# A change to a kernel

A Trainium2 kernel in Tile. Each change is traced through the code before it is run; then its result is given, and at the end why.

## The inputs

From the reference program:

~~~python
D_MODEL = 2048
BATCH = 1
SEQ = 256
DEPTH = 1
RET_HEADS = 4
RET_HEAD_DIM = 256
RET_WIDTH = RET_HEADS * RET_HEAD_DIM
RET_CHUNK = 128
RET_ROPE_THETA = 10000.0
MOBA_HEADS = 8
MOBA_HEAD_DIM = 128
MOBA_WIDTH = MOBA_HEADS * MOBA_HEAD_DIM
MOBA_BLOCK = 256
MOBA_TOPK = 3
MOBA_Q_CHUNK = 64
ROPE_THETA = 500000.0
ROT_DIM = MOBA_HEAD_DIM // 4
D_FF = 5632
CONV_WIDTH = 3
EPS = 1e-6
IN_SIZES = (RET_WIDTH, RET_WIDTH, RET_WIDTH, RET_WIDTH,
            MOBA_WIDTH, MOBA_WIDTH, MOBA_WIDTH,
            D_MODEL, D_MODEL)
IN_TOTAL = sum(IN_SIZES)
kernel_name = "hybrid_retention_moba_convffn"
_drawn_inputs = setup_inputs
def setup_inputs(seed: int = 0) -> dict:
    key = jax.random.key(seed)
    ks = jax.random.split(key, 14)
    f32 = jnp.float32
    def normal(k, shape, scale):
        return jax.random.normal(k, shape, f32) * scale
    def gain(k, shape):
        return 1.0 + 0.05 * jax.random.normal(k, shape, f32)
    return {
        "x": jax.random.normal(ks[0], (BATCH, SEQ, D_MODEL), f32),
        "attn_norm_w": gain(ks[1], (DEPTH, D_MODEL)),
        "w_in": normal(ks[2], (DEPTH, D_MODEL, IN_TOTAL), D_MODEL ** -0.5),
        "ret_norm_w": gain(ks[3], (DEPTH, RET_WIDTH)),
        "w_ret_up": normal(ks[4], (DEPTH, RET_WIDTH, D_MODEL), RET_WIDTH ** -0.5),
        "w_moba_up": normal(ks[5], (DEPTH, MOBA_WIDTH, D_MODEL), MOBA_WIDTH ** -0.5),
        "w_out": normal(ks[6], (DEPTH, D_MODEL, D_MODEL), D_MODEL ** -0.5),
        "ffn_norm_w": gain(ks[7], (DEPTH, D_MODEL)),
        "w_ffn_up": normal(ks[8], (DEPTH, D_MODEL, 2 * D_FF), D_MODEL ** -0.5),
        "conv_w": normal(ks[9], (DEPTH, CONV_WIDTH, 2 * D_FF), CONV_WIDTH ** -0.5),
        "conv_b": normal(ks[10], (DEPTH, 2 * D_FF), 0.01),
        "w_ffn_down": normal(ks[11], (DEPTH, D_FF, D_MODEL), D_FF ** -0.5),
        "final_norm_w": gain(ks[12], (D_MODEL,)),
    }
def setup_inputs(seed=0):
    import zlib
    import numpy as np
    out = dict(_drawn_inputs(seed))
    spreads = {}
    factors = {'ret_norm_w': 3.491, 'conv_b': 8.0}
    for name, (base, spread) in spreads.items():
        noise = np.random.default_rng([zlib.crc32(name.encode()), seed]).standard_normal(out[name].shape)
        drawn = base * np.exp(spread * noise) if base else spread * noise
        out[name] = __import__('jax').numpy.asarray(drawn.astype(out[name].dtype))
    for name, factor in factors.items():
        out[name] = (out[name] * factor).astype(out[name].dtype)
    return out
~~~

## The kernel

This version passes the check below. Parts that the changes do not touch are left out, as marked.

~~~python
import functools
from contextlib import ExitStack
import numpy as np
import concourse.bass as bass
import concourse.tile as tile
from concourse import mybir
from concourse._compat import with_exitstack
F32 = mybir.dt.float32
F32R = mybir.dt.float32r
AF = mybir.ActivationFunctionType
OP = mybir.AluOpType
AX = mybir.AxisListType
PSUM = bass.MemoryType.PSUM
P = 128
S = 256
NT = S // P
D = 2048
KD = D // P
RH, RD = 4, 256
MH, MD = 8, 128
DFF = 5632
NFB = DFF // P
CW = 512
EPS = 1e-6
MASKED = -1e30
V_ATTN, V_RET, V_FFN, V_CONV = 0, 16, 24, 40
NVEC = V_CONV + 4 * 2 * NFB
RAW_BUFS, PART_BUFS = 5, 4
def pieces_in():
    rw, mw = RH * RD, MH * MD
    rq, rk, rv, rg = 0, rw, 2 * rw, 3 * rw
    mq = 4 * rw
    mk, mv = mq + mw, mq + 2 * mw
    gr = mq + 3 * mw
    gm = gr + D
    out = []
    for hg in range(2):
        for hp in range(2):
            h = 4 * hg + 2 * hp
            out.append(("mqk", h, [(b + MD * x, MD) for x in (h, h + 1) for b in (mk, mq)]))
            if hp == 0:
                out.append(("mv", hg, [(mv + CW * hg, CW)]))
    for hg in range(2):
        vg = [("rv", hg, [(rv + CW * hg, CW)]), ("rg", hg, [(rg + CW * hg, CW)])]
        qk = [("rqk", h, [(rk + RD * h, RD), (rq + RD * h, RD)]) for h in (2 * hg, 2 * hg + 1)]
        out += qk + vg if hg else vg + qk
    gates = [(("gr", c, [(gr + CW * c, CW)]), ("gm", c, [(gm + CW * c, CW)])) for c in range(D // CW)]
    return out, gates
def plan():
    first, gates = pieces_in()
    groups = [(k, n, "w_in", cols, D) for k, n, cols in first]
    for c in range(D // CW):
        for k, n, cols in gates[c]:
            groups.append((k, n, "w_in", cols, D))
        groups.append(("um", c, "w_moba_up", [(CW * c, CW)], MH * MD))
        groups.append(("ur", c, "w_ret_up", [(CW * c, CW)], RH * RD))
    for c in range(D // CW):
        groups.append(("wo", c, "w_out", [(CW * c, CW)], D))
    for f in range(0, NFB, 2):
        cols = [(b + P * x, P) for x in (f, f + 1) for b in (0, DFF)]
        groups.append(("up", f, "w_ffn_up", cols, D))
    for c in range(D // CW):
        groups.append(("dn", c, "w_ffn_down", [(CW * c, CW)], DFF))
    return groups
SEVEN = ((3, 4, 6, 7, 8, 10, 11, 12, 14, 15, 16, 18, 19), (1, 2, 3, 4, 6, 7, 8, 10, 11, 12, 14, 15, 16))
SEVEN_K = ((0, 1, 2, 3, 4, 5, 6, 7, 8, 9, 10, 11, 12), (4, 5, 8, 9, 11, 12, 10, 0, 1, 2, 3, 6, 7))
IN_PLACE = (3, 6, 10, 14, 18, 23, 32, 36)
SUMS_IN_UP = (6, 10, 12, 14, 18, 20, 22, 24, 28, 32, 36, 38, 40)
SUMS_FROM = {1: (1, "xb2"), 2: (2, "xb1"), 3: (3, "xb1"), 4: (4, "q1"), 5: (5, "q1"), 6: (6, "ua"), 8: (7, "wa"),
             10: (8, "xb1"), 11: (9, "xb1"), 12: (10, "xb2"), 13: (11, "ua"), 15: (12, "wa"), 27: (0, "q1"), 28: (1, "q1"),
             30: (2, "ua"), 31: (3, "wa"), 33: (6, "xb2"), 35: (7, "ua")}
RELOADS, WEIGHTS_AT = (13, 16, 34, 36), 15
PAD = 8
SEVEN_GATES, SEVEN_OUT = ((4, 5, 6),) + ((0, 1, 3, 4, 6),) * 2 + ((0, 1, 2, 4, 5, 6),), ((3, 4, 5), (1, 2, 4))
GATES_AT, SUMS_AT_ONCE = 56, (4, 12, 15, 18, 24, 27, 30, 36, 40, 51, 57, 60)
SUMS_IN_GATES = (0, 9, 33)
MADE_NEAR = {25: (19, 21)}
PREPARED_AT = (5, 19, 23, 27, 31, 33, 35, 38, 40, 43, 46, 51)
PREPARED_IN = "p01p01p01p10"
def paired(first, where, n):
    rest = list(range(len(where), n))
    out = []
    for i in range(n):
        k = where.index(i) if i in where else rest.pop(0)
        out.append((i in where, [(g, k) for g in first]))
    return out
def middle():
    out = []
    for c in range(D // CW):
        out += paired([("gr", c), ("gm", c)], SEVEN_GATES[c], KD // 2)
        for g in (("um", c), ("ur", c)):
            out += [(False, [(g, k), (g, k + 1)]) for k in (0, 2)]
    for p in range(2):
        out += paired([("wo", 2 * p), ("wo", 2 * p + 1)], SEVEN_OUT[p], KD // 2)
    return out
def down():
    out = []
    for p, where in enumerate(SEVEN):
        c = 2 * p
        rest = list(range(len(where), NFB // 4 * 2))
        for i in range(NFB // 2):
            if p == 1 and i == NFB // 2 - 4:
                for d in (c, c + 1):
                    out += [(False, [(rest[j], d), (rest[j + 1], d)]) for j in (0, 2)]
                break
            k = SEVEN_K[p][where.index(i)] if i in where else rest.pop(0)
            out.append((i in where, [(k, c), (k, c + 1)]))
    return out
@with_exitstack
def block(ctx: ExitStack, tc: tile.TileContext, a):
    nc = tc.nc
    groups = plan()
    sb = ctx.enter_context(tc.tile_pool(name="sb", bufs=1))
    rp = ctx.enter_context(tc.tile_pool(name="rp", bufs=1, side="right"))
    wp = ctx.enter_context(tc.tile_pool(name="wp", bufs=1))
    wq = ctx.enter_context(tc.tile_pool(name="wq", bufs=1))
    ps = ctx.enter_context(tc.tile_pool(name="ps", bufs=1, space=PSUM))
    banks = ExitStack()
    spare = {"att": banks.enter_context(tc.tile_pool(name="psa", bufs=1, space=PSUM))}
    px = ctx.enter_context(tc.tile_pool(name="px", bufs=1))
    left, right = ExitStack(), ExitStack()
    dr = ctx.enter_context(tc.tile_pool(name="dr", bufs=1, space=bass.MemoryType.DRAM))
    above = ExitStack()
    ctx.enter_context(tc.manual_schedule())
    def pool(stack, name, side="left"):
        return stack.enter_context(tc.tile_pool(name=name, bufs=1, side=side))
    rt = pool(above, "rt", "right")
    def f32(ap):
        return ap.bitcast(F32)
    raws, parts = {}, {}
    wts = a["wts"]
    n_halves = wts.shape[0]
    at_half, order = {}, []
    for kind, n, _, _, rows in groups:
        at_half[kind, n] = sum(r for *_, r in groups[:len(at_half)]) // 256
    for kind, n, _, _, rows in groups:
        if kind == "gr" and n == 0:
            order += [at_half[g] + k for _, two in middle() for g, k in two]
        if kind == "up" or len(order) < at_half["gr", 0]:
            order += range(at_half[kind, n], at_half[kind, n] + rows // 256)
    order += [at_half["dn", c] + k for _, two in down() for k, c in two]
    down_at = n_halves // 2 - NFB
    ready = [GATES_AT + i for i, (seven, two) in enumerate(middle())
             if seven and i not in SUMS_AT_ONCE and i not in MADE_NEAR]
    near = {2 * (GATES_AT + i): i for i in MADE_NEAR}
    assert len(ready) == len(PREPARED_AT)
    ready += [down_at + i for i, (seven, _) in enumerate(down()) if seven and i not in IN_PLACE]
    ready = {2 * i: j for j, i in enumerate(ready)}
    in_gates = sorted(list(near) + [n for n, j in ready.items() if j < len(PREPARED_AT)])
    first_out = in_gates.index(min(n for n in in_gates if n >= 2 * (GATES_AT + 48)))
    differences = dr.tile([len(ready), P, 4 * CW], F32, name="differences")
    sums_kept = dr.tile([len(SUMS_IN_UP), P, 2 * CW], F32, name="sums_kept")
    def flat(tile):
        return tile.rearrange("p a b -> p (a b)")
    def make_ready(j, b, waits):
        n = next(n for n, i in ready.items() if i == j)
        def fetch():
            for h in range(2):
                nc.sync.dma_start(flat(b[:, 2 * h:2 * h + 2, :]), wts[order[n + h]])
        steps = [
            fetch,
            lambda: nc.vector.tensor_sub(b[:, 1:4:2, :], twice(b[:, 3, :]), b[:, 1:3, :]),
            lambda: nc.vector.tensor_sub(b[:, 2, :], b[:, 2, :], b[:, 1, :]),
            lambda: nc.vector.tensor_sub(b[:, 0, :], b[:, 0, :], b[:, 2, :]),
            lambda: nc.sync.dma_start(differences[j], flat(b))]
        for step, wait in zip(steps, waits + (0,)):
            step()
            for _ in range(wait):
                yield
    def spans(n):
        step = CW if n < 1 else 2 * CW
        return [slice(c, c + step) for c in range(0, 2 * CW, step)]
    def load(n, *some):
        if n < n_halves:
            if n not in raws:
                raws[n] = rp.tile([P, 2 * CW], F32, name="raw", bufs=RAW_BUFS)
            if n - 1 in ready:
                nc.sync.dma_start(raws[n][:, :CW], wts[order[n], :, :CW])
                nc.sync.dma_start(raws[n][:, CW:], differences[ready[n - 1], :, 3 * CW:])
                return
            for w in some or spans(n):
                nc.sync.dma_start(raws[n][:, w], wts[order[n], :, w])
    got = []
    def get_gate(u):
        if u < len(in_gates):
            if u == 0:
                got.extend(two_of(rt.tile([P, 2, 3, CW], F32, name="got", tag="p", bufs=1)))
            if in_gates[u] not in near:
                nc.sync.dma_start(flat(got[u % 2]), differences[ready[in_gates[u]], :, :3 * CW])
    def make_near(n, step):
        full, b22 = got[in_gates.index(n) % 2], big["tt"][in_gates.index(n) % 2]
        if step == 0:
            nc.sync.dma_start(flat(full[:, 0:2, :]), wts[order[n]])
            nc.sync.dma_start(full[:, 2, :], wts[order[n + 1], :, :CW])
            nc.sync.dma_start(b22, wts[order[n + 1], :, CW:])
        else:
            nc.vector.tensor_sub(full[:, 1, :], b22, full[:, 1, :])
            nc.vector.tensor_sub(full[:, 2, :], full[:, 2, :], full[:, 1, :])
            nc.vector.tensor_sub(full[:, 0, :], full[:, 0, :], full[:, 2, :])
    def split_gate(n, th, tl):
        u = in_gates.index(n)
        full = got[u % 2]
        if isinstance(th, list):
            for i in range(3):
                split2(th[i], tl[i], full[:, i, :])
        else:
            split2(th, tl, full)
        if u + 2 != first_out + 1:
            get_gate(u + 2)
    def part(n, *some):
        if n < n_halves:
            if n not in parts:
                parts[n] = [wp.tile([P, 2 * CW], F32R, name=x, bufs=PART_BUFS) for x in ("whi", "wlo")]
            for w in some or spans(n):
                split2(parts[n][0][:, w], parts[n][1][:, w], raws[n][:, w])
            if not some or some[0] == spans(n)[-1]:
                raws.pop(n)
                load(n + RAW_BUFS)
    def split2(hi, lo, full, scale=None):
        if scale is None:
            nc.scalar.activation(hi, full, AF.Copy)
            nc.vector.tensor_sub(lo, full, f32(hi))
        else:
            nc.scalar.activation(hi, full, AF.Copy, scale=scale)
            nc.vector.scalar_tensor_tensor(lo, full, scale, f32(hi), op0=OP.mult, op1=OP.subtract)
    stream, between = [], []
    def mm(out, a, b, to=between, **kw):
        to.append(lambda: nc.tensor.matmul(out, a, b, **kw))
    def mm3(out, ah, al, bh, bl, start, stop, **kw):
        mm(out, ah, bh, start=start, stop=False, **kw)
        mm(out, ah, bl, start=False, stop=False, **kw)
        mm(out, al, bh, start=False, stop=stop, **kw)
    def all3(products):
        for bank, edges, ah, al, bh, bl in products:
            for x in (ah, al):
                begin, end = edges(1)
                mm(bank, x, bh, start=begin, stop=end, to=stream)
        for bank, edges, ah, al, bh, bl in products:
            begin, end = edges(1)
            mm(bank, ah, bl, start=begin, stop=end, to=stream)
    def flip(out, full):
        between.append(lambda: nc.tensor.transpose(out, full, ident))
    def issue():
        middle = len(stream) // 2
        for one_mm in stream[:middle] + between + stream[middle:]:
            one_mm()
        stream.clear()
        between.clear()
    def att(name):
        return spare["att"].tile([P, 512], F32, name=name, tag="att", bufs=4)
    def first_pair():
        return ps.tile([P, 2, 512], F32, name="acc", bufs=2)
    def second_pair():
        if "up" not in spare:
            banks.close()
            spare.pop("att")
            spare["up"] = banks.enter_context(tc.tile_pool(name="psu", bufs=1, space=PSUM))
        return spare["up"].tile([P, 2, 512], F32, name="acc2", bufs=2)
    def pair(ap):
        return ap.rearrange("p (a t) -> p a t", a=2)
    def twice(ap):
        return ap[:, None, :].to_broadcast([ap.shape[0], 2, ap.shape[1]])
    def rsqrt(name, ss, n):
        nt = ss.shape[1]
        ms = sb.tile([P, nt], F32, name=name + "ms", bufs=2)
        nc.vector.tensor_scalar(ms, ss, 1.0 / n, EPS, op0=OP.mult, op1=OP.add)
        r = sb.tile([P, nt], F32, name=name, bufs=2)
        nc.gpsimd.tensor_tensor(r, ms, mhalf[:, :nt], op=OP.pow)
        return r
    def across(r):
        t = att("across")
        for j in range(NT):
            mm(t[:, j * P:(j + 1) * P], r[:, j:j + 1].to_broadcast([P, P]), ident, start=True, stop=True)
        return t[:, :S]
    tasks = []
    def spawn(task, *args, after=0):
        def stages():
            for _ in range(after):
                yield
            rest = task(*args)
            if rest is not None:
                yield from rest
        tasks.append(stages())
    def run_tasks():
        for g in list(tasks):
            try:
                next(g)
            except StopIteration:
                tasks.remove(g)
    sb.tile([P, PAD], F32, name="pad")
    vec = sb.tile([P, NVEC], F32, name="vec")
    ident = sb.tile([P, P], F32, name="ident")
    early = sb.tile([P, 1], F32, name="early")
    nc.gpsimd.memset(early, 1.0)
    mhalf = sb.tile([P, NT], F32, name="mhalf")
    nc.gpsimd.memset(mhalf, -0.5)
    xtiles = []
    for i, n in enumerate((4, 4, 2, 6)):
        x = px.tile([P, n, 2, S], F32R, name=f"xb{i}", bufs=1)
# ... lines 300 to 302 left out
    ot = {k: px.tile([P, 8, S], F32R, name="ot" + k) for k in ("rh", "rl", "mh", "ml")}
# ... lines 304 to 310 left out
    def load_x(k, n=4):
        if k % 8 == 0:
            x = big["xt"][k // 8] = wq.tile([P, 2, D // 2], F32, name="xt", tag=f"q{k // 8}", bufs=1)
            for i in range(2):
                xts[k // 4 + i] = x[:, i, :].rearrange("p (k t) -> p k t", t=S)
        nc.sync.dma_start(xts[k // 4][:, k % 4:k % 4 + n, :], a["xT"][:, k:k + n, :])
    def part_x(k):
        for j in range(k, min(k + 2, KD)):
            split2(xh[j], xl[j], xts[j // 4][:, j % 4, :], vec[:, V_ATTN + j:V_ATTN + j + 1])
            if k == 0:
                part(0, spans(0)[j])
    def setup():
        cst = {}
        def fetch(*names):
            for name in names:
                p = a[name].shape[0]
                cst[name] = p0.tile([p, a[name].shape[1]], F32, name=name)
                nc.sync.dma_start(cst[name], a[name])
        for _ in range(3):
            yield
        sums = p0.tile([P, NT, 2], F32, name="sums")
        rows = []
        def fetch_rows():
            i = len(rows)
            rows.append(big["xt"][i // 2][:, i % 2, :])
            nc.sync.dma_start(rows[i], xrows[:, i // 2, (i % 2) * D // 2:(i % 2 + 1) * D // 2])
        def square(i):
            nc.scalar.activation(rows[i], rows[i], AF.Square, accum_out=sums[:, i // 2, i % 2:i % 2 + 1])
# ... lines 339 to 351 left out
        k1["mask"] = p1.tile([P, P], F32, name="maskf")
# ... lines 353 to 355 left out
        ss = p0.tile([P, NT], F32, name="ss")
# ... lines 357 to 361 left out
        for name, p in (("rcos", P), ("mcos", P), ("msin", 32)):
            k1[name] = p1.tile([p, S], F32, name=name + "r")
            nc.vector.tensor_mul(k1[name], cst[name], b[:p])
        k1["rsin"] = p1.tile([P, 2, S], F32, name="rsinr")
# ... lines 366 to 368 left out
        k1["decay"] = p1.tile([P, RH, S], F32, name="decay")
        nc.sync.dma_start(k1["decay"], a["decay"])
        nc.sync.dma_start(vec[:, V_RET:], a["vec"][:, V_RET:])
    def keep_v(fulls, vh, vl):
        for t, full in enumerate(fulls):
            split2(vh[:, t], vl[:, t], full.rearrange("p (h d) -> p h d", h=vh.shape[2]), k1["r1"][:, t:t + 1])
    swap16 = [(i + 16) % 32 for i in range(32)]
    def summed(acc, name):
        full = p1.tile([P, 2, S], F32, name=name, tag="full", bufs=2)
        nc.scalar.activation(full, acc[:, :, S:], AF.Copy)
        nc.vector.tensor_add(full, acc[:, :, :S], full)
        return full
    def moba(full, h):
        sw = p1.tile([32, 2, S], F32, name="sw", tag="tmp", bufs=2)
# ... lines 383 to 387 left out
        both = p1.tile([P, 2, 2, S], F32R, name="mkq", tag="kq", bufs=4)
# ... lines 389 to 395 left out
        st = p1.tile([P, 3, 2], F32, name="st", bufs=2)
        pe = p1.tile([P, 384], F32, name="pe", bufs=2)
# ... lines 398 to 407 left out
        ri = p1.tile([P, 2], F32, name="ri", bufs=2)
# ... lines 409 to 417 left out
        th = p1.tile([P, 384], F32R, name="th", bufs=2)
        tl = p1.tile([P, 384], F32R, name="tl", bufs=2)
# ... lines 420 to 428 left out
    def retention(fulls, h):
        hv = slice((h % 2) * RD, (h % 2 + 1) * RD)
        hs, ls = [], []
        for full in fulls:
            b = p1.tile([P, 2, S], F32, name="rb", tag="tmp", bufs=2)
# ... lines 434 to 438 left out
        for full in fulls:
            both = p1.tile([P, 2, 2, S], F32R, name="rkq", tag="kq", bufs=4)
# ... lines 441 to 451 left out
        full = p1.tile([P, 384], F32, name="sd", tag="pe", bufs=2)
        nc.vector.tensor_mul(full[:, :S], s[:, :S], k1["decay"][:, h, :])
        rest = p1.tile([P, 2, P], F32, name="rest", bufs=1)
# ... lines 455 to 457 left out
        th = p1.tile([P, 384], F32R, name="rth", tag="th", bufs=2)
        tl = p1.tile([P, 384], F32R, name="rtl", tag="tl", bufs=2)
# ... lines 460 to 469 left out
        ss = p1.tile([P, NT], F32, name="rss", bufs=2)
        on = p1.tile([P, NT, RD], F32, name="on", **({"tag": "full", "bufs": 2} if h == 3 else {"bufs": 1}))
# ... lines 472 to 493 left out
    def renew_x():
        x = px.tile([P, 6, 2, S], F32R, name="xb3", bufs=1)
        for j in range(3):
            xtiles[5 + j] = x[:, 2 * j:2 * j + 2]
        for k in range(10, KD):
            xb[k] = xtiles[k // 2][:, k % 2]
            xh[k], xl[k] = xb[k][:, 0, :], xb[k][:, 1, :]
    def flips(full, two, c, gates):
# ... lines 502 to 507 left out
        for b in range(2):
            k = 4 * c + 2 * b
            if gates:
                if len(big["mh"]) == c:
                    for x, tag in zip("hl", (("mgh2", "mgl2"), ("room", "g4"))[c - 2]):
                        big["m" + x].append(big["pm"].tile([P, 4, S], F32R, name=f"mg{x}{c}", tag=tag, bufs=1))
# ... lines 514 to 518 left out
    def x2_half(pool_x, tag):
        return pool_x.tile([P, NT, 2 * CW], F32, name="x2", tag=tag, bufs=1)
    def x2_of(c, n=1):
        return big["x2"][c // 2][:, :, c % 2 * CW:(c % 2 + n) * CW]
    def squares(c):
        x2 = x2_of(c)
        for t in range(NT):
            nc.scalar.activation(big["junk"], x2[:, t, :], AF.Square, accum_out=big["ss2"][:, t, c:c + 1])
    def second_norm():
        ss = sb.tile([P, NT], F32, name="ss2t")
        nc.vector.reduce_sum(ss, big["ss2"], axis=AX.X)
        r = rsqrt("r2", ss, D)
        yield
        b = across(r)
        yield
        big["r2b"] = sb.tile([P, S], F32, name="r2b")
        nc.vector.tensor_copy(big["r2b"], b)
    def ffn_slot(f):
        if f < 8:
            return ot["rh"][:, f, :], ot["rl"][:, f, :]
        if f < 16:
            return ot["mh"][:, f - 8, :], ot["ml"][:, f - 8, :]
        return big["gh"][:, f - 16, :], big["gl"][:, f - 16, :]
# ... lines 542 to 561 left out
    def finish(acc, t, more):
        c, half = D // CW - 1, CW // 2
        x3, v3 = [x[:, t, :] for x in big["x2"]], slice(CW, 2 * CW)
        ms = sb.tile([P, 3], F32, name="r3ms", bufs=2)
        r = sb.tile([P, 1], F32, name="r3", bufs=2)
# ... lines 567 to 588 left out
        for h, b, e in ((0, 3, 4), (1, 0, 2), (1, 2, 3), (1, 3, 4)):
            v = x3[h][:, b * half:e * half]
            if (h, b) == (1, 3):
                nc.vector.scalar_tensor_tensor(v, v, r, wf[:, half:], op0=OP.mult, op1=OP.mult)
            elif t == 0 and (h, b) == (1, 0):
                nc.scalar.activation(v, v, AF.Copy, scale=r)
            else:
# ... lines 596 to 598 left out
    def by_k(*tiles):
        return [[x[:, k, :] for k in range(x.shape[1])] for x in tiles]
    def opened(kind, n):
        if kind in ("mv", "rv"):
            if kind == "mv":
                now[kind, n] = [ot["m" + x][:, 4 * n:4 * n + 4, :].rearrange("p h (t d) -> p t h d", t=NT) for x in "hl"]
            else:
                now[kind, n] = [ot["r" + x][:, 4 * n:4 * n + 4, :].rearrange("p (h t) d -> p t h d", t=NT) for x in "hl"]
        elif kind == "rg":
            now[kind, n] = p1.tile([P, NT, CW], F32, name="gate", bufs=1)
        if kind == "rv" and n == 1:
            right.close()
            big["pg"] = pool(right, "pg", "right")
        return xh, xl
    def gated(c):
        return [big[pg].tile([P, NT, CW], F32, name=name, bufs=1) for pg, name in (
            ("pg" if c % 2 == 0 else "pg2", f"sr{c % 2}"), ("pg", "sm"))]
    def middle_pool():
        assert not tasks, len(tasks)
        left.close()
        pm = big["pm"] = pool(left, "pm")
        big["pg2"] = pool(right, "pg2", "right")
        for x in "hl":
            big["m" + x] = [pm.tile([P, 4, S], F32R, name=f"mg{x}{c}") for c in range(2)]
        big["room"] = two_of(pm.tile([P, 2, CW], F32, name="room"))
        big["tt"] = two_of(pm.tile([P, 2, CW], F32, name="tt"))
        big["th"], big["tl"] = (pm.tile([P, 3, CW], F32R, name="t" + x) for x in "hl")
    def closed(kind, n, acc, more):
        if kind in ("mv", "rv"):
            if kind == "mv":
                both = p1.tile([P, NT, CW], F32, name="vfull", tag="gate", bufs=1)
                fulls = [both[:, t, :] for t in range(NT)]
            else:
                fulls = [p1.tile([P, CW], F32, name="vfull", tag="full", bufs=2) for _ in range(NT)]
            for t, full in enumerate(fulls):
                nc.scalar.activation(full, acc[:, t, :], AF.Copy)
            spawn(keep_v, fulls, *now[kind, n], after=0 if kind == "rv" else 1 if n else 3)
        elif kind == "rg":
            for t in range(NT):
                nc.scalar.activation(now[kind, n][:, t, :], acc[:, t, :], AF.Silu, scale=k1["r1"][:, t:t + 1])
        elif kind == "mqk":
            for x, t in enumerate((acc, more)):
                spawn(moba, summed(t, "mfull"), n + x, after=5 + x if n == 0 else 2 * x)
        elif kind == "rqk":
            spawn(retention, [summed(t, "rfull") for t in (acc, more)], n)
        elif kind == "up":
            if n == 0:
                assert not tasks, len(tasks)
                left.close()
                right.close()
                above.close()
                pf = big["pf"] = pool(left, "pf")
                big["gh"], big["gl"] = (pf.tile([P, NFB - 16, S], F32R, name="g" + x) for x in "hl")
                big["s4"] = pf.tile([P, 2, 4, P], F32R, name="made", tag="wa", bufs=1)
                ua, ub = (pf.tile([P, n * S + 4], F32, name=x, bufs=1) for x, n in (("ua", 4), ("ub", 6)))
                y1, u1 = ua[:, :2 * S], ua[:, 2 * S:]
                u0, y0 = ub[:, :2 * S + 4], ub[:, 2 * S + 4:4 * S + 4]
                g = pf.tile([P, 2 * S], F32, name="g")
                big["room"] = [ub[:, 4 * S + 4:]]
                big["u"], big["y"] = [pair(u0), pair(u1)], [pair(y0), pair(y1)]
                big["g"], big["junk"] = two_of(pair(g)), g
                for u in big["u"]:
                    nc.vector.memset(u[:, :, 0:2], 0.0)
            spawn(ffn, acc, n)
            spawn(ffn, more, n + 1, after=2)
    idle = p1.tile([P, 2, S], F32, name="idle", tag="tmp", bufs=2)
# ... lines 665 to 683 left out
    spawn(setup)
    def wide_products(accs, k0, halves, nk, blocks):
        tiles = [(k0 + 2 * h + j, hl, b, slice(j * CW + b * P, j * CW + (b + 1) * P))
                 for h, hl in enumerate(halves) for j in range(2) for b in blocks]
        for kt, (hi, _), b, w in tiles:
            mm(accs[b], hi[:, w], xb[kt], start=kt == 0, stop=False, to=stream)
        for kt, (_, lo), b, w in tiles:
            mm(accs[b][:, :S], lo[:, w], xh[kt], start=False, stop=kt == nk - 1, to=stream)
    def split_three(th, tl, tt):
        if len(tt) == 3:
            th, tl = [turned_round(x if isinstance(x, list) else three(x)) for x in (th, tl)]
            for one in zip(th, tl, tt):
                split2(*one)
        else:
            split2(th, tl, tt[3])
    def seven_parts(n, tt, th, tl, first=None, whole=True):
        r, q = raws.pop(n), raws.pop(n + 1)
        b11, b21, b12, b22 = r[:, :CW], r[:, CW:], q[:, :CW], q[:, CW:]
        for i in range(2):
            parts[n + i] = [wp.tile([P, 2 * CW], F32R, name=x, bufs=PART_BUFS) for x in ("whi", "wlo")]
# ... lines 704 to 708 left out
        split2(*parts[n + 1], q)
        if first is not None:
            first()
        if whole:
# ... lines 713 to 715 left out
    def turned_round(x):
        return [x[1], x[2], x[0]]
    def three(tile):
        return [tile[:, x, :] for x in range(3)]
    def two_blocks(k, kind="dn"):
        f = 2 * k
        if kind in ("gr", "gm"):
            return [xtiles[k][:, :, x, :] for x in range(2)]
        if kind in ("um", "ur", "wo"):
# ... lines 725 to 732 left out
    def sums_tile(pool_k, tag):
        return pool_k.tile([P, 2, 4, P], F32R, name="s", tag=tag, bufs=1)
    def gate_sums(k):
        if k % 2 == 0:
            big.setdefault("sums", []).append(wq.tile([P, 2, 2, 4, P], F32R, name="s", tag=f"q{1 - k // 2}", bufs=1))
        return big["sums"][k // 2][:, k % 2]
    def seven_sums(k, out, kind="dn", later=False):
# ... lines 740 to 749 left out
        def rest():
            hi, lo = out[:, 0], out[:, 1]
            nc.scalar.activation(hi, sums, AF.Copy)
            nc.vector.tensor_sub(lo, sums, f32(hi))
# ... lines 754 to 758 left out
    def close_sums():
        while open_sums:
            open_sums.pop(0)()
    def get_sums(k, tag):
        if tag in ("xb1", "q1"):
            if k % 2 == 0:
                big[tag] = (px if tag == "xb1" else wq).tile([P, 2, 2, 4, P], F32R, name="s", tag=tag, bufs=1)
            s = big[tag][:, k % 2]
        else:
            s = sums_tile(px if tag == "xb2" else big["pf"], tag)
        big["s", "dn", k] = s
        nc.sync.dma_start(f32(s).rearrange("p a i t -> p (a i t)"), sums_kept[k])
    def get_differences(j):
        n = sevens[j] if j < len(sevens) else None
        if n in ready:
            nc.sync.dma_start(flat(big["got"][j % 2]), differences[ready[n], :, :3 * CW])
    def split_differences(j, th, tl):
        split2(th, tl, big["got"][j % 2])
        if j == 1:
            big["got"][1] = big["pf"].tile([P, 3, CW], F32, name="got", tag="ub", bufs=1)
        get_differences(j + 2)
    def seven_products(xs, sums, t124, accs, halves):
        def a(t, kk):
            return [x[:, kk, t * P:(t + 1) * P] for x in xs]
        def b(half, kk):
            return [x[:, kk * CW:(kk + 1) * CW] for x in halves[half]]
        ss = [[sums[:, x, i, :] for x in range(2)] for i in range(4)]
        t1, t2, t4 = t124
        all3([(accs.bank(key), functools.partial(accs.edges, key), *x, *y) for key, x, y in (
            ((0, 0), a(0, 0), b(0, 0)), ((0, 1), ss[3], b(1, 0)), ("e0", a(0, 1), b(0, 1)), ("e3", ss[2], b(1, 1)),
            ("e1", ss[0], t1), ("e2", ss[1], t2), ((1, 0), a(1, 0), t4))])
    def plain_products(two, xs_of, accs, halves):
        some = []
        for (k, j), (hi, lo) in zip(two, halves):
            xs = xs_of(k)
            for kk in range(2):
                w = slice(kk * CW, (kk + 1) * CW)
                some += [(accs.bank((t, j)), functools.partial(accs.edges, (t, j)),
                          *(x[:, kk, t * P:(t + 1) * P] for x in xs), hi[:, w], lo[:, w]) for t in range(NT)]
        all3(some)
    class Banks:
        def __init__(self, main, extra, slots):
            self.main, self.extra, self.left = main, extra, {}
            for seven, two in slots:
                keys = [(0, 0), (0, 1), (1, 0), "e0", "e1", "e2", "e3"] if seven else [
                    (t, j) for j in two for t in range(NT) for _ in range(2)]
                for key in keys:
                    self.left[key] = self.left.get(key, 0) + 3
            self.fresh = set(self.left)
        def bank(self, key):
            if isinstance(key, str):
                return self.extra[int(key[1])]
            return self.main[key[1]][key[0]]
        def edges(self, key, n):
            begin = key in self.fresh
            self.fresh.discard(key)
            self.left[key] -= n
            return begin, self.left[key] == 0
    def two_of(t):
        return [t[:, i, :] for i in range(2)]
    def gathered(banks_of, c, v):
        e = [banks_of.bank(f"e{i}") for i in range(4)]
        (x11, x12), (x21, x22) = [[x2_of(c + j)[:, t, :] for j in range(2)] for t in range(NT)]
        nc.scalar.activation(v, e[2], AF.Copy)
        nc.vector.tensor_add(x11, e[0], x11)
        nc.vector.tensor_add(v, e[0], v)
        nc.vector.tensor_add(x12, x12, v)
        nc.vector.tensor_add(x12, e[1], x12)
        yield
        nc.vector.tensor_add(v, e[3], v)
        nc.vector.tensor_add(x21, x21, v)
        nc.vector.tensor_add(x22, x22, v)
        nc.vector.tensor_add(x22, e[1], x22)
    def gates_gathered(banks_of, sr, sm):
        e = [banks_of.bank(f"e{i}") for i in range(4)]
        nc.scalar.activation(sr[:, 0, :], e[0], AF.Copy)
        nc.vector.tensor_add(sm[:, 0, :], e[2], sr[:, 0, :])
        nc.vector.tensor_add(sr[:, 1, :], e[3], sm[:, 0, :])
        nc.vector.tensor_add(sm[:, 1, :], e[1], sr[:, 1, :])
        nc.vector.tensor_add(sm[:, 0, :], e[1], sm[:, 0, :])
    def gates_done(banks_of, sr, sm):
        for j, out in enumerate((sr, sm)):
            for t in range(NT):
                nc.vector.tensor_add(out[:, t, :], banks_of.bank((t, j)), out[:, t, :])
                nc.scalar.activation(out[:, t, :], out[:, t, :], AF.Sigmoid, scale=k1["r1"][:, t:t + 1])
    def times(two, out):
        for t in range(NT):
            nc.vector.tensor_mul(out[:, t, :], two[t], out[:, t, :])
    def summed_up(two, c):
        for t in range(NT):
            x2 = x2_of(c)[:, t, :]
            nc.vector.tensor_add(x2, two[t], x2)
    def middle_slots(slot):
        slots = middle()
        fa, fb = two_of(first_pair()), two_of(first_pair())
        sr, sm = gated(0)
        t124 = [two_of(p1.tile([P, 2, CW], F32R, name="t", tag="kq", bufs=4)) for _ in range(3)]
        th, tl = [list(x) for x in zip(*t124)]
        t124 = turned_round(t124)
        for i, (seven, two) in enumerate(slots):
            c, q = divmod(i, 12)
            out = i >= 48
            if out:
                q = i - 48
            kind = two[0][0][0]
            if i == 0:
                at = Banks([fa, fb], [], [(sv, (0, 1)) for sv, _ in slots[i:i + 8]])
                get_gate(0)
                get_gate(1)
            elif i == 4:
                z = [att("z") for _ in range(4)]
                fc, r = z[:2], [z[3], z[2]]
                at.extra = [fc[0], *r, fc[1]]
            elif not out and q == 0:
                at = Banks([fa, fb], [fc[0], *r, fc[1]], [(sv, (0, 1)) for sv, _ in slots[i:i + 8]])
            elif not out and q in (8, 10):
                at = Banks([r if q == 8 else fa], [], [(False, (0, 0))] * 2)
            elif out and q % 8 == 0:
                at = Banks(*(([fc, r], fa + fb) if q else ([fa, fb], fc + r)),
                           [(sv, (0, 1)) for sv, _ in slots[i:i + 8]])
            if out and q == 3:
                right.close()
                po = pool(right, "po", "right")
                big["junk"] = po.tile([P, CW], F32, name="junk")
                v = po.tile([P, CW], F32, name="v")
                for k in ("ss2", "ss3"):
                    big[k] = sb.tile([P, NT, 4 + (k == "ss3")], F32, name=k)
            if out and q == 0:
                big["x2"] = [x2_half(wq, f"q{i}") for i in range(2)]
            if out and q in (0, 1, 8, 9):
                h, t = q // 8, q % 8
                nc.sync.dma_start(big["x2"][h][:, t, :], xrows[:, t, 2 * CW * h:2 * CW * (h + 1)])
            if out and q % 8 == SEVEN_OUT[q // 8][-1] + 2:
                for _ in gather:
                    pass
                if q > 8:
                    turned = [flips(x2_of(j), bank, j, False)
                              for j, bank in enumerate((fa, fb))]
                    for g in turned:
                        next(g)
            elif out and q == 15:
                for g in turned:
                    for _ in g:
                        pass
            elif not out and q == SEVEN_GATES[c][-1] + 1:
                gates_gathered(at, sr, sm)
            if i == 8:
                middle_pool()
                th, tl = big["th"], big["tl"]
                t124 = turned_round(list(zip(three(th), three(tl))))
            n = 2 * (slot + 1)
            def summed_out():
                for j, bank in enumerate((fa, fb)):
                    summed_up(bank, j)
                    spawn(squares, j, after=1)
            if q == 0 and seven:
                times(r, sr)
            if i in (12, 36):
                split_three(th, tl, tt)
            if i + 1 < len(slots) and slots[i + 1][0] and n not in ready and n not in near:
                if out:
                    tt = got[len(in_gates) % 2]
                    tt = turned_round(three(tt)) + [tt]
                elif i < 8:
                    tt = [p1.tile([P, CW], F32, name="tt", tag=x, bufs=2) for x in ("tmp", "tmp", "full")]
                else:
                    tt = big["tt"] + [big["room"][0]]
                seven_parts(n, tt, th, tl, summed_out if out and q == 8 else run_tasks if i == 50 else None, i not in (11, 35))
                if i == 50:
                    get_gate(first_out + 1)
            else:
                if n in near:
                    b12, b22 = raws[n + 1][:, :CW], raws[n + 1][:, CW:]
                    nc.vector.tensor_sub(b22, b22, b12)
                part(n)
                part(n + 1)
                if (n in ready or n in near) and not seven:
                    split_gate(n, th, tl)
            close_sums()
            for at_i, steps in MADE_NEAR.items():
                if i in steps:
                    make_near(2 * (GATES_AT + at_i), steps.index(i))
            if i and q == 0:
                if not seven:
                    times(r, sr)
                nc.vector.tensor_add(sr, sr, sm)
                last_sr = sr
                if out:
                    spawn(flips, sr, fc, c - 1, True, after=1)
                else:
                    sr, sm = gated(c)
            if not out:
                if i == 46:
                    big["out"] = px.tile([P, 3, 2, 4, P], F32R, name="s", tag="xb3", bufs=1)
                if i in (46, 47):
                    seven_sums(i - 46, big["out"][:, i - 46], "wo")
                if q == 8:
                    gates_done(gates, sr, sm)
                    if c:
                        spawn(flips, last_sr, fc, c - 1, True)
                elif q == 10:
                    times(r, sm)
                if q == 7:
                    gates = at
            else:
                if q % 8 == SEVEN_OUT[q // 8][-1] + 1:
                    gather = gathered(at, q // 8 * 2, v)
                    next(gather)
            run_tasks()
            if i in SUMS_IN_GATES:
                k = SUMS_IN_GATES.index(i) + 3
                seven_sums(k, gate_sums(k) if k < 4 else sums_tile(big["pm"], ("g4", "mgl2")[k - 4]), "gr", True)
            elif i == 49:
                big["room"] = big["tt"]
                seven_sums(2, big["out"][:, 2], "wo")
            halves = [parts.pop(2 * slot + h) for h in range(2)]
            if seven:
                k = two[0][1]
                seven_products(two_blocks(k, kind), big["s", "wo" if out else "gr", k], t124, at, halves)
            else:
                js = (0, 0) if two[0][0] == two[1][0] else (0, 1)
                plain_products([(k, j) for (_, k), j in zip(two, js)], lambda k: two_blocks(k, kind), at, halves)
            issue()
            if (n in ready or n in near) and seven:
                split_gate(n, th, tl)
            slot += 1
            if not out and q == 11:
                r, fa, fb, fc = fa, fb, fc, r
        renew_x()
        for j, bank in ((2, fc), (3, r)):
            summed_up(bank, j)
            spawn(flips, x2_of(j), bank, j, False, after=j - 2)
        for j in (2, 3):
            spawn(squares, j)
        spawn(second_norm, after=1)
        return slot
    def added(acc, c, squares=True):
        x3 = x2_of(c)
        nc.vector.tensor_add(x3, acc, x3)
        if squares:
            yield
            for t in range(NT):
                nc.scalar.activation(big["junk"], x3[:, t, :], AF.Square, accum_out=big["ss3"][:, t, c:c + 1])
    def weighted(c, n):
        x3 = x2_of(c, n)
        wf = big["wf"][:, c * CW:(c + n) * CW]
        nc.vector.tensor_mul(x3, x3, wf[:, None, :].to_broadcast([P, NT, n * CW]))
    def down_slots(slot):
        slots = down()
        per = len(slots) // 2
        tiles = [[first_pair(), first_pair()], None]
        th, tl = [big["t"][:, x:x + 3, :] for x in (0, 3)]
        t124 = turned_round(list(zip(three(th), three(tl))))
        room = wq.tile([P, 4, CW], F32, name="got", tag="q0", bufs=1)
        v = room[:, 3, :]
        big["got"] = [room[:, :3, :], wq.tile([P, 4, CW], F32, name="got1", tag="q1", bufs=1)[:, :3, :]]
        get_differences(1)
        done = 0
        for i, (seven, where) in enumerate(slots):
            p, q = divmod(i, per)
            if p == 0 and q == 3:
                tiles[1] = [second_pair(), second_pair()]
            if q == 0:
                at = Banks([two_of(x) for x in tiles[p]], [], [
                    (sv, [d - 2 * p for _, d in two]) for sv, two in slots[p * per:(p + 1) * per - 2 * p]])
# ... lines 1024 to 1026 left out
            next_seven = i + 1 < len(slots) and slots[i + 1][0]
            if next_seven and n not in ready:
                assert not seven
                full = big["got"][done % 2]
                seven_parts(n, turned_round(three(full)) + [full], th, tl, run_tasks if i == per else None)
                get_differences(done + 2)
            elif i + 1 < len(slots):
                part(n)
                part(n + 1)
                if next_seven and not seven:
                    split_differences(done, th, tl)
            if i in SUMS_FROM:
# ... lines 1039 to 1041 left out
            if i in RELOADS:
                h, t = divmod(RELOADS.index(i), 2)
                if h and not t:
                    big["x2"][1] = x2_half(px, "xb1")
                nc.sync.dma_start(big["x2"][h][:, t, :], orows[:, t, 2 * CW * h:2 * CW * (h + 1)])
            if q == SEVEN[p][-1] + 1:
                spawn(gathered, at, 2 * p, v)
            if p == 1 and q == WEIGHTS_AT:
                big["wf"] = wq.tile([P, NT, 2 * CW], F32, name="wf", tag="q1", bufs=1)
# ... lines 1051 to 1062 left out
            if seven:
                k = where[0][0]
                seven_products(two_blocks(k), big["s", "dn", k], t124, at, halves)
                issue()
            elif p == 1 and q >= per - 2:
                if q == per - 2:
                    held = list(zip(where, halves))
# ... lines 1070 to 1099 left out
                split_differences(done, th, tl)
            done += next_seven
            slot += 1
            if p == 0 and q == per - 1:
                assert not tasks, len(tasks)
                for d in range(2):
                    spawn(added, tiles[0][d], d)
    def products(kind, n, act, accs, kc, halves, tokens, nk):
        if len(accs) == 4:
            if kind == "up" and n > 0:
                wide_products(accs, 4 * kc, halves, nk, range(4))
            elif slot < 3:
                for h in range(2):
                    wide_products(accs, 4 * kc + 2 * h, halves[h:h + 1], nk, range(4))
            else:
                for blocks in ((0, 1), (2, 3)):
                    wide_products(accs, 4 * kc, halves, nk, blocks)
            return
        for h, (hi, lo) in enumerate(halves):
            for j in range(2):
                kt = 4 * kc + 2 * h + j
                begin, end = kt == 0, kt == nk - 1
                xs = [x[kt] for x in act]
                w = slice(j * CW, (j + 1) * CW)
                for t in tokens:
                    tok = slice(t * P, (t + 1) * P)
                    mm3(accs[t], xs[0][:, tok], xs[1][:, tok], hi[:, w], lo[:, w], begin, end, to=stream)
    def run_makers():
        for one in list(makers):
            if next(one, makers) is makers:
                makers.remove(one)
    sevens = [2 * (down_at + i) for i, (seven, _) in enumerate(down()) if seven]
    slot, makers = 0, []
    fetched_at = {}
    for j, at in enumerate(PREPARED_AT):
        fetched_at[at - 3] = j
    for kind, n, _, _, rows in groups:
        if kind == "gr" and n == 0:
            slot = middle_slots(slot)
        if kind in ("gr", "gm", "um", "ur", "wo", "dn"):
            continue
        nk = rows // P
        act = opened(kind, n)
        two_banks = second_pair if kind == "up" and n % 4 else first_pair
        acc = two_banks()
        accs = [acc[:, t, :] for t in range(NT)]
        more = two_banks() if kind in ("mqk", "rqk", "up") else None
        if more is not None:
            accs += [more[:, t, :] for t in range(NT)]
        for kc in range(nk // 4):
            for h in range(2):
                part_x(4 * slot + 4 + 2 * h)
                part(2 * slot + 2 + h)
            if kind == "rg" and n == 1 and kc in (1, 2):
                if kc == 1:
                    big["room"] = [p1.tile([P, CW], F32, name="room", tag=x, bufs=2) for x in ("tmp", "full")]
                seven_sums(kc - 1, gate_sums(kc - 1), "gr")
            if kind == "up" and n == 2:
                h, t = divmod(kc, 2)
                nc.sync.dma_start(orows[:, t, 2 * CW * h:2 * CW * (h + 1)], big["x2"][h][:, t, :])
            if kind == "up" and n in SUMS_IN_UP and kc in (1, 3):
                k = SUMS_IN_UP.index(n)
                if kc == 3:
                    nc.sync.dma_start(sums_kept[k], f32(big["s4"]).rearrange("p a i t -> p (a i t)"))
                else:
                    seven_sums(k, big["s4"])
            run_tasks()
            if kind == "rg" and n == 1 and kc == 3:
                seven_sums(2, gate_sums(2), "gr", True)
            if slot in fetched_at:
                j = fetched_at[slot]
                if PREPARED_IN[j] != "p":
                    b = wq.tile([P, 4, CW], F32, name="b", tag="q" + PREPARED_IN[j], bufs=1)
                else:
                    b = rt.tile([P, 6, CW], F32, name="b", tag="p", bufs=1)[:, :4, :]
                makers.append(make_ready(j, b, (PREPARED_AT[j] - slot, 0, 0, 1)))
            if kind == "up":
                j, at = divmod(2 * n + kc - 8, 4)
                j += len(PREPARED_AT)
                if at == 0 and j >= len(PREPARED_AT) and j in ready.values():
                    b = wq.tile([P, 4, CW], F32, name="b", tag=f"q{(j - len(PREPARED_AT)) % 2}", bufs=1)
                    makers.append(make_ready(j, b, (3, 1, 1, 2)))
            behind = kind in ("mqk", "rqk") and kc == nk // 4 - 1
            if not behind:
                run_makers()
            if kind == "up" and n == NFB - 2 and kc == 3:
                get_sums(0, "wa")
            halves = [parts.pop(2 * slot + h) for h in range(2)]
            products(kind, n, act, accs, kc, halves, range(NT), nk)
            issue()
            slot += 1
        closed(kind, n, acc, more)
        if behind:
            run_makers()
    assert slot == down_at and not makers
    big["t"] = px.tile([P, 6, CW], F32R, name="t", tag="xb3", bufs=1)
    down_slots(slot)
    assert not tasks and not between
    right.close()
    left.close()
    banks.close()
def stream(inputs):
    out = []
    for _, _, name, cols, rows in plan():
        w = inputs[name].reshape(rows, -1)
        w = np.concatenate([w[:, c:c + n] for c, n in cols], axis=1)
        out.append(w.reshape(rows // 256, 2, P, CW).transpose(0, 2, 1, 3).reshape(-1, P, 2 * CW))
    return np.concatenate(out, axis=0)
def constants():
    f = np.float32
    pos = np.arange(S, dtype=f)
    def angles(rot, theta):
        inv = f(theta) ** (-np.arange(0, rot, 2, dtype=f) / f(rot))
        ang = (pos[:, None] * inv[None, :]).astype(f).T
        return np.cos(ang).astype(f), np.sin(ang).astype(f)
    rcos, rsin = angles(RD, 10000.0)
    c, s = angles(MD // 4, 500000.0)
    mcos = np.concatenate([c, c, np.ones((MD - 32, S), f)])
    msin = np.concatenate([-s, s])
    lg = np.log1p(-np.exp2(f(-5) - np.arange(RH, dtype=f))).astype(f)
    diff = pos[None, :] - pos[:P, None]
    dec = np.where(diff >= 0, np.exp(lg[:, None, None] * np.maximum(diff, 0)[None]), 0).astype(f) * f(RD ** -0.5)
    decay = dec.transpose(1, 0, 2)
    i = np.arange(P)
    mask = np.where(i[None, :] <= i[:, None], f(0), f(MASKED))
    return {"rcos": rcos, "rsin": rsin, "mcos": mcos, "msin": msin, "decay": decay,
            "ident": np.eye(P, dtype=f), "mask": mask}
def kernel(**inputs):
    import concourse.bacc as bacc
    from concourse.bass_utils import run_bass_kernel_spmd
    arr = {k: np.asarray(v) for k, v in inputs.items()}
    x = arr["x"].reshape(S, D)
    def columns(v):
        return v.reshape(-1, P).T
    conv = np.concatenate([arr["conv_w"].reshape(3, -1), arr["conv_b"].reshape(1, -1)])
    conv = conv.reshape(4, 2 * NFB, P).transpose(2, 1, 0).reshape(P, -1)
    ins = {
        "wts": stream(arr),
        "x": x,
        "xT": x.T.reshape(KD, P, S).transpose(1, 0, 2),
        "vec": np.concatenate([columns(arr["attn_norm_w"]), columns(arr["ret_norm_w"]), columns(arr["ffn_norm_w"]),
                               conv], axis=1),
        "wf": arr["final_norm_w"],
        **constants(),
    }
    nc = bacc.Bacc("TRN2", target_bir_lowering=False, num_devices=1)
    arrays, aps = {}, {}
    for name, v in ins.items():
        v = np.ascontiguousarray(v)
        arrays[f"in_{name}"] = v
        aps[name] = nc.dram_tensor(f"in_{name}", v.shape, mybir.dt.from_np(v.dtype), kind="ExternalInput").ap()
    aps["out"] = nc.dram_tensor("out_0", (S, D), F32, kind="ExternalOutput").ap()
    with tile.TileContext(nc) as tc:
        block(tc, aps)
    r = run_bass_kernel_spmd(nc, [arrays], core_ids=[0])
    return r.results[0]["out_0"].reshape(1, S, D)
~~~

## The check

Each version is built for the chip and then run in the instruction-level simulator with its race detector on. The run must end, and the outputs must be finite and agree with the reference within bounds. A version can fail by a data race, a semaphore race, a deadlock, NaN or inf, wrong values, a read of memory that it has not written, or a refusal by the build. The simulator fills memory that was never written with NaN and refuses most reads of bytes that still belong to an earlier tile. Tile gives a tile its slot at its first write; tiles of one tag take their slots in the order in which the code first writes them, while other ready work may be reordered; a deadlock over slots is found when the kernel is built.

## Change 1, to the kernel above

~~~diff
--- before.py
+++ after.py
@@ -75,8 +75,8 @@
 GATES_AT, SUMS_AT_ONCE = 56, (4, 12, 15, 18, 24, 27, 30, 36, 40, 51, 57, 60)
 SUMS_IN_GATES = (0, 9, 33)
 MADE_NEAR = {25: (19, 21)}
-PREPARED_AT = (5, 19, 23, 27, 31, 33, 35, 38, 40, 43, 46, 51)
-PREPARED_IN = "p01p01p01p10"
+PREPARED_AT = (5, 19, 23, 27, 31, 33, 34, 38, 42, 46, 51, 55)
+PREPARED_IN = "p01p01p01p0p"
 def paired(first, where, n):
     rest = list(range(len(where), n))
     out = []
@@ -863,8 +863,6 @@
             kind = two[0][0][0]
             if i == 0:
                 at = Banks([fa, fb], [], [(sv, (0, 1)) for sv, _ in slots[i:i + 8]])
-                get_gate(0)
-                get_gate(1)
             elif i == 4:
                 z = [att("z") for _ in range(4)]
                 fc, r = z[:2], [z[3], z[2]]
@@ -938,6 +936,11 @@
             for at_i, steps in MADE_NEAR.items():
                 if i in steps:
                     make_near(2 * (GATES_AT + at_i), steps.index(i))
+            if i == 0:
+                run_makers()
+            elif i == 2:
+                get_gate(0)
+                get_gate(1)
             if i and q == 0:
                 if not seven:
                     times(r, sr)
@@ -1179,9 +1182,7 @@
                 if at == 0 and j >= len(PREPARED_AT) and j in ready.values():
                     b = wq.tile([P, 4, CW], F32, name="b", tag=f"q{(j - len(PREPARED_AT)) % 2}", bufs=1)
                     makers.append(make_ready(j, b, (3, 1, 1, 2)))
-            behind = kind in ("mqk", "rqk") and kc == nk // 4 - 1
-            if not behind:
-                run_makers()
+            run_makers()
             if kind == "up" and n == NFB - 2 and kc == 3:
                 get_sums(0, "wa")
             halves = [parts.pop(2 * slot + h) for h in range(2)]
@@ -1189,8 +1190,6 @@
             issue()
             slot += 1
         closed(kind, n, acc, more)
-        if behind:
-            run_makers()
     assert slot == down_at and not makers
     big["t"] = px.tile([P, 6, CW], F32R, name="t", tag="xb3", bufs=1)
     down_slots(slot)
~~~

### Trace

1. Hunks in order.
 - `PREPARED_AT` and `PREPARED_IN`: times of makers j=6 and j=8..11 move; j=10 goes from `q1` to `q0`, j=11 from `q0` to `p`.
 - `get_gate(0)`, `get_gate(1)` leave the i==0 setup of `middle_slots`.
 - At i==0 `run_makers()` is added; at i==2 the two `get_gate` calls return (tag `p`, DRAM `differences`).
 - `behind` goes: `run_makers()` now always precedes the products.
 - The late `run_makers()` after `closed` goes.

2. Slot numbers. 14 groups of 4 slots give 56: mqk 0-3, mv 4-7, mqk 8-15, mv 16-19, mqk 20-23, rv 24-27, rg 28-31, rqk 32-47, rv 48-51, rg 52-55. Middle slot i is slot 56+i. The seven-slots outside `SUMS_AT_ONCE` and 25 are 5, 6, 13, 16, 28, 37, 38, 41, 42, 52, 53, 58: 12, matching 12 times and 12 letters. The assert on the length holds.

3. Maker timing. `fetched_at[at - 3] = j` gives keys 2, 16, 20, 24, 28, 30, 31, 35, 39, 43, 48, 52, all distinct and below 56. Waits are `(3, 0, 0, 1)` plus 0: fetch at s, three subtractions at s+3, store at s+4. Stores: 6, 20, 24, 28, 32, 34, 35, 39, 43, 47, 52, 56.

4. Does any tag have two makers alive?
 - `p`: j0 2-6, j3 24-28, j6 31-35, j9 43-47, j11 52-56.
 - `q0`: j1 16-20, j4 28-32, j7 35-39, j10 48-52.
 - `q1`: j2 20-24, j5 30-34, j8 39-43.
 No overlaps. Slots 31 to 33 hold three makers, j4, j5 and j6, in q0, q1 and p.

5. Other owners of these tags. `gate_sums(k)` uses `tag=f"q{1 - k // 2}"`: k=0 opens q1 at slot 53 (rg n=1, kc 1); the last q1 maker stored at 43. k=2 opens q0 at slot 55; j10's store is issued at 52. The `xt` tiles precede j1 at 16 and j2 at 20, whose slots did not move. `x2_half` takes q0, q1 at i=48, much later. No owner is displaced while live.

6. Does j11 finish? Its `next` calls: slot 52 fetches and yields once, 53 and 54 yield, 55 subtracts and yields, and the fifth call must store. The group loop has no slot 56, since `middle_slots` runs there. The new `if i == 0: run_makers()` is that fifth call; the generator then ends and is removed by `makers.remove(one)`. `run_makers` and `makers` are bound before the group loop calls `middle_slots`, so the closure resolves. `assert ... not makers` is unaffected.

7. Tag `p` against `got`. `got` is created in `get_gate` when u == 0, now at i=2, and is first written there by DMA. j11's last access, `nc.sync.dma_start(differences[j], flat(b))`, comes at i=0. The slot handover thus follows the final reader in code order; the wait for the store's completion is Tile's release. Had `got` stayed at i=0, it would have preceded that store.

8. Is `got` read before i=2? `split_gate` needs n = 2*(slot+1) in `ready` or `near`: the first is n=122, at i=4, after `issue()`, because slot 4 is itself seven. `make_near` steps come at 19 and 21. For i<8, `seven_parts` takes p1 tiles as `tt`. So the first read is two slots after the fetch; `get_gate(u + 2)` comes only from `split_gate`.

9. Contents of `differences`. `load(123)` reads j0's last quarter from `part(118)` at i=2; j0 was stored at slot 6. j11 belongs to i=58, and its readers come long after slot 56. j9 and j10 (i=52, 53) are stored at 47 and 52. Every DRAM row is written before its reads in trace order, and it is a Tile tile, so the dependency is tracked.

10. Removed `behind`. It affected slots 3, 11, 15, 23, 35, 39, 43, 47. Now j2's subtractions fall at 23 before the products, and stores at 35, 39, 43, 47 and fetches at 35, 39, 43 likewise. Maker steps touch only `b`, `wts` and `differences`; nothing there waits for TensorE or PSUM. At 35, j6 stores p and j7 fetches q0, which was freed by the store at 32. No variable `behind` remains in use.

11. Could the sync queue lock up? The `got` fetch at i=2 waits for the i=0 store, which waits for slot-55 VectorE work, which waits for the slot-52 fetch. Each lies earlier in its queue; none waits on a later load. The q0 writer at i=0 waits for the store at 52, also earlier. No cycle forms.

12. Space and legality: the set of tags and their slot sizes are unchanged. `seven_parts`, `seven_sums` and `setup` are partly left out, but no line in them changed.

13. Weighing: the riskiest new access is the reuse of `p` by `got` after j11; it is closed by the store at i==0 preceding `get_gate(0)` at i==2. No fault was found; the forecast is that the version passes.

Verdict before the run: it passes the check (chance of passing: 95 in 100).

### Result

The version passed the check. It also gave the right result on a Trainium2 chip.

## Why change 1 passed

A near version deadlocked:

~~~text
DeadlockException: Deadlock detected!
Tile got_3416 (needed by I-3417, InstDMACopy from kernel.py::189) is waiting for a slot of tag 'p' of pool 'rt' (bufs=1); all of that tag's slots are held by b_3101.
If the tiles on a line above must be live at the same time, raise bufs= for their tag or give some of them another tag.
  line 1249, in kernel: with tile.TileContext(nc) as tc:
~~~

From that version to this one:

~~~diff
--- before.py
+++ after.py
@@ -937,5 +937,7 @@
                 if i in steps:
                     make_near(2 * (GATES_AT + at_i), steps.index(i))
-            if i == 2:
+            if i == 0:
+                run_makers()
+            elif i == 2:
                 get_gate(0)
                 get_gate(1)
~~~

The place most easily broken is tag `p` of pool `rt`, with one slot: maker j=11 holds it as `b`, and `got` takes it next. j=11 starts at slot 52. Its waits `(3, 0, 0, 1)` put the subtractions at slot 55 and its fifth step, `nc.sync.dma_start(differences[j], flat(b))`, at slot 56. Slot 56 is i=0 of `middle_slots`, which the group loop does not drive, so only the added `if i == 0:` / `run_makers()` issues that store. `got` is first written at i=2, after it in the code, so the slot can be released first.

The near version lacks exactly that call. There the next `run_makers()` in the code comes in the `up` groups, after `middle_slots` has returned, so `b` still has an access to come when `got` is due. The message says so: `got_3416` waits for tag `p` of pool `rt` (bufs=1), "all of that tag's slots are held by b_3101". That `b_3101` is j=11's tile is likely; the message does not number the maker.

The deciding rule, from the code and the message: with one slot, and both accesses on one engine's queue under `tc.manual_schedule()`, the old tile's last access must precede the new tile's first write in the code.

The trace in hindsight. The outcome and its cause were right. Steps 6 and 7 decided it: the fifth `next` call falls at slot 56, and the store then precedes `got` at i=2. The near run confirms step 6's point that the group loop has no slot 56.

Step 4 is false in "Slots 31 to 33 hold three makers": j4 runs 28-32, j5 30-34 and j6 31-35, so three are alive only at slots 31 and 32. The non-overlap per tag stands.

The pass and the chip run settle the doubt of step 11 about a lock-up. Step 12 left the parts of `seven_parts`, `seven_sums` and `setup` that are not printed unread; no line of them changed.

To carry over. When a stepped generator is moved later under `tc.manual_schedule()`, count its remaining steps against the loop that drives it: the step that frees a single-slot tag, if it is on the same engine's queue as the first write of the next tile of that tag, must be issued before that write in the code.
